# A change to a kernel

A Trainium2 kernel in Tile. Each change is traced through the code before it is run; then its result is given, and at the end why.

## The inputs

From the reference program:

~~~python
D_MODEL = 1024
BATCH = 1
SEQ = 1024
DEPTH = 1
DEC_BATCH = 8
DEC_SEQ = 4
PAST_LEN = 8192
PAGE_SIZE = 128
CONV_WIDTH = 3
W_CONV = D_MODEL
D_SG = D_MODEL
SG_CHUNK = 128
SG_GROUPS = 4
N_MEM = 256
MEM_HEADS = 4
MEM_HEAD_DIM = D_MODEL // MEM_HEADS
D_ATT = MEM_HEADS * MEM_HEAD_DIM
N_BRANCH = 3
D_FF = 2816
D_IN = 3 * W_CONV + 2 * D_SG + D_ATT + N_BRANCH * D_MODEL
EPS = 1e-6
kernel_name = "gated_branch_shortconv_sgu_memattn_convffn_step"
_first_inputs = setup_inputs
_narrow_inputs = setup_inputs
~~~

The reference program's inputs, by name, type and shape:

~~~text
x_prompt: float32 [1, 1024, 1024]
x_sample: float32 [8, 4, 1024]
mem_prompt: float32 [1, 256, 1024]
cache_conv_a: float32 [1, 8, 2, 1024]
cache_conv_ffn: float32 [1, 8, 2, 5632]
cache_mem_k: float32 [1, 8, 256, 4, 256]
cache_mem_v: float32 [1, 8, 256, 4, 256]
norm_mix_g: float32 [1, 1024]
w_in: float32 [1, 1024, 9216]
conv_a_w: float32 [1, 3, 1024]
sg_ln_g: float32 [1, 1024]
sg_w: float32 [1, 4, 128, 128]
sg_b: float32 [1, 4, 128]
norm_mem_g: float32 [1, 1024]
w_k: float32 [1, 1024, 1024]
w_v: float32 [1, 1024, 1024]
w_o: float32 [1, 1024, 1024]
norm_ffn_g: float32 [1, 1024]
w_up: float32 [1, 1024, 5632]
conv_f_w: float32 [1, 3, 5632]
conv_f_b: float32 [1, 5632]
w_down: float32 [1, 2816, 1024]
norm_final_g: float32 [1024]
~~~

## The kernel

This version passes the check below. Parts that the changes do not touch are left out, as marked.

~~~python
from collections import deque
from contextlib import ExitStack
import concourse.bass as bass
import concourse.tile as tile
from concourse import mybir
from concourse._compat import with_exitstack
from concourse.masks import make_identity
F32 = mybir.dt.float32
F32R = mybir.dt.float32r
AF = mybir.ActivationFunctionType
ALU = mybir.AluOpType
AX = mybir.AxisListType
P = 128
D = 1024
NP = 1024
NB, NS = 8, 4
T = NP + NB * NS
CH = 352
KT = 8
# ... lines 20 to 22 left out
EPS = 1e-6
SLOT = 1088
HB = 2 + NP + NB * 6
PIECES = [(c * CH + o, n) for c in range(3) for o, n in ((0, 128), (128, 128), (256, 96))]
class Slots:
    def __init__(self, pool, n, dtype, name):
        self.free = deque(
            pool.tile([P, SLOT], dtype, name=f"{name}{i}", tag=f"{name}{i}") for i in range(n)
        )
    def get(self):
        return self.free.popleft()
    def put(self, *tiles):
        self.free.extend(tiles)
def v3(t, a, b):
    return t[:, : a * b].rearrange("p (a b) -> p a b", b=b)
def f32(ap):
    return ap.bitcast(F32)
@with_exitstack
def layer_step(ctx: ExitStack, tc: tile.TileContext, I, O):
    nc = tc.nc
    mmul = nc.tensor.matmul
    x_p, x_s = I["x_prompt"][0], I["x_sample"].rearrange("b t d -> (b t) d")
    w_in, w_o, w_up, w_down = (I[n][0] for n in ("w_in", "w_o", "w_up", "w_down"))
    const = ctx.enter_context(tc.tile_pool(name="const", bufs=1))
    ring = ctx.enter_context(tc.tile_pool(name="ring", bufs=2))
    small = ctx.enter_context(tc.tile_pool(name="small", bufs=4))
    psm = ctx.enter_context(tc.tile_pool(name="psm", bufs=3, space=bass.MemoryType.PSUM))
    psa = ctx.enter_context(tc.tile_pool(name="psa", bufs=4, space=bass.MemoryType.PSUM))
    psc = ctx.enter_context(tc.tile_pool(name="psc", bufs=1, space=bass.MemoryType.PSUM))
    dram = ctx.enter_context(tc.tile_pool(name="dram", bufs=1, space=bass.MemoryType.DRAM))
    zhi = const.tile([P, KT, T], F32R, name="zhi")
    zlo = const.tile([P, KT, T], F32R, name="zlo")
    S = const.tile([P, KT, T], F32, name="S")
    ident = const.tile([P, P], F32, name="ident")
    ones = const.tile([P, P], F32, name="ones")
    fold = const.tile([P, 32], F32, name="fold")
    vec = const.tile([P, 224], F32, name="vec")
    hal_a = const.tile([P, 8, 16], F32, name="hal_a")
# ... lines 61 to 66 stand in the diff
    def col(i):
        return vec[:, i : i + 1]
    def bank(tag="aux"):
        pool = {"aux": psa, "mm": psm, "acc": psc}[tag]
        return pool.tile([P, 512], F32, name=tag, tag=tag)
    aux = deque()
    slots_left = [1]
    def weave():
        n = -(-len(aux) // slots_left[0])
# ... lines 76 to 79 left out
    def pace(n):
        slots_left[0] = n
    def drain():
        while aux:
            aux.popleft()()
    units = []
    def unit_cols(w, c0, k0=0, nk=KT, cols=P, hold=False):
        src = w[k0 * P : (k0 + nk) * P, c0 : c0 + cols]
        units.append((src.rearrange("(k p) c -> p k c", p=P), nk, cols, hold))
# ... lines 89 to 94 left out
    for n in ("w_k", "w_v"):
        for half in range(2):
            for k in range(0, KT, 2):
                unit_cols(I[n][0], half * 512, k0=k, nk=2, cols=512)
    for h in range(4):
        f0, f1 = 2 * h, 2 * h + 1
        seq = [("q", f0), ("q", f1)]
        for f in (f0, f1):
            seq += [("h", f), ("c", f), ("b", f)]
        for n in ("u", "gB", "gA", "gM"):
# ... lines 105 to 113 stand in the diff
            unit_cols(w_down, q * w, k0=j0, nk=nk, cols=w)
    for j in range(NJ):
        unit_cols(w_up, j * P)
        if j in DOWN:
            down_units(*DOWN[j])
        unit_cols(w_up, FF + j * P)
    for c in range(3):
        down_units(18, 4)
    state = {"loaded": 0, "split": 0, "used": 0}
    stage, split, kept = {}, {}, {}
    def load_unit():
        i = state["loaded"]
        if i < len(units):
            src, nk, cols, _ = units[i]
            t = ring.tile([P, nk, cols], F32, name="ws", tag="ws", bufs=3)
# ... lines 129 to 131 left out
    def split_unit():
        i = state["split"]
        if i < len(units):
            _, nk, cols, hold = units[i]
            t = stage.pop(i)
            if hold:
                kept[i] = rs.get(), rs.get()
                hi, lo = (v3(x, nk, cols) for x in kept[i])
            else:
                hi = ring.tile([P, nk, cols], F32R, name="wh", tag="wh", bufs=3)
                lo = ring.tile([P, nk, cols], F32R, name="wl", tag="wl", bufs=3)
            nc.scalar.copy(out=hi, in_=t)
            nc.vector.tensor_tensor(out=lo, in0=t, in1=f32(hi), op=ALU.subtract)
            split[i] = (hi, lo)
            state["split"] += 1
    def next_unit():
        i = state["used"]
        while state["split"] <= i:
            if state["loaded"] <= i:
                load_unit()
            split_unit()
        state["used"] += 1
        return split.pop(i)
    def ahead():
        while state["split"] < min(state["used"] + 2, state["loaded"]):
            split_unit()
        while state["loaded"] < min(state["used"] + 4, len(units)):
            load_unit()
    def three(ps, wh, wl, xh, xl, first, last):
        mmul(ps, lhsT=wh, rhs=xh, start=first, stop=False)
        mmul(ps, lhsT=wh, rhs=xl, start=False, stop=False)
        mmul(ps, lhsT=wl, rhs=xh, start=False, stop=last)
    def chunk(w, c, evac, early=None):
        wh, wl = w
        ps = bank("mm")[:, :CH]
        r = slice(c * CH, c * CH + CH)
        for k in range(KT):
            three(ps, wh[:, k, :], wl[:, k, :], zhi[:, k, r], zlo[:, k, r], k == 0, k == KT - 1)
            if k == 0 and early:
                early()
            if k == 3:
                weave()
        evac(c, r, ps)
        weave()
    def main(evac):
        w = next_unit()
        for c in range(3):
            chunk(w, c, evac, ahead if c == 0 else None)
    def rsqrt(ms, out, tmp, n):
# ... lines 181 to 191 stand in the diff
        t0, t1 = c * CH, min((c + 1) * CH, NP)
        segs = [(o[:, t0:t1], lambda k: hb[:, t0 + k : t1 + k])]
        if c == 2:
            hs = hb[:, 1026:HB].rearrange("p (b x) -> p b x", x=6)
            segs.append((o[:, NP:T].rearrange("p (b x) -> p b x", x=4), lambda k: hs[:, :, k : k + 4]))
        return segs
    def conv(c, hb, o, w0, step, first=True):
        for dst, src in segments(c, hb, o):
            if first:
                nc.vector.tensor_scalar_mul(dst, src(2), col(w0 + 2 * step))
# ... lines 202 to 237 left out
        nc.scalar.copy(out=r[: 18 * cnt, :P], in_=b[: 18 * cnt, :P])
        for dst, a, n in ((prompt, 0, 2 * cnt), (sample, 2 * cnt, 16 * cnt)):
# ... lines 240 to 243 left out
    with tc.manual_schedule():
        slots = ctx.enter_context(tc.tile_pool(name="slots", bufs=1))
        fs = Slots(slots, 8, F32, "fs")
        rs = Slots(slots, 9, F32R, "rs")
        tail_f = [slots.tile([P, 18, 4], F32, name=f"tail_f{i}") for i in range(4)]
        tail_f += [slots.tile([P, 18, 2], F32, name=f"tail_g{i}") for i in range(2)]
        held = {}
        def x_load(j):
            held[j] = fs.get()
            load_x(held[j], *PIECES[j])
# ... lines 254 to 260 stand in the diff
            a = I[name][0]
            a = a.rearrange("k (f c) -> (k f) c", c=P) if len(a.shape) == 2 else a.rearrange("(f c) -> f c", c=P)
            nc.scalar.dma_start(out=ra[at : at + n, :P], in_=a)
            at += n
        x_load(1)
        load_unit()
        x_load(2)
# ... lines 268 to 275 stand in the diff
        for base in (0, -4):
            nc.gpsimd.affine_select(
                out=fold.rearrange("p (b t) -> p b t", t=4),
# ... lines 279 to 281 left out
                base=base,
                pattern=[[-8, 8], [-1, 4]],
                channel_multiplier=1,
# ... lines 285 to 294 stand in the diff
            nc.scalar.activation(out=sq[:n, :D], in_=xt[:n, :D], func=AF.Square, accum_out=ss[:n])
            fs.put(sq)
            nc.vector.tensor_scalar(
                out=ms[:n], in0=ss[:n], scalar1=1.0 / D, scalar2=EPS, op0=ALU.mult, op1=ALU.add
            )
            rsqrt(ms, r, tmp, n)
# ... lines 301 to 307 stand in the diff
                f = 4 * half + i
                nc.tensor.transpose(bv[:, i, :], xt[:n, f * P : (f + 1) * P], ident[:n, :n])
            z = fs.get()
            zv = v3(z, 4, n)
            fr = slice(4 * half, 4 * half + 4)
            nc.vector.tensor_tensor(
                out=zv,
                in0=bv,
                in1=vec[:, g + 4 * half : g + 4 * half + 4].unsqueeze(2).to_broadcast([P, 4, n]),
# ... lines 317 to 341 stand in the diff
            def __getitem__(self, key):
                p, k, r = key
                if isinstance(k, slice):
                    return self.v[k.start // 4][p, :, r]
                return self.v[k // 4][p, k % 4, r]
        mh = [rs.get(), rs.get()]
        ml = [rs.get(), rs.get()]
        mhi, mlo = Two(mh), Two(ml)
        mem = []
        def mem_load():
            for i in range(2):
                mem.append(fs.get())
# ... lines 354 to 360 stand in the diff
        wt = rs.get()
        sgb = lng = None
        wtv = v3(wt, 4, 256)
        def prep_sg(g):
            def go():
                t = fs.get()
                nc.sync.dma_start(out=t[:, :P], in_=I["sg_w"][0, g])
                nc.gpsimd.affine_select(
                    out=t[:, :P], in_=t[:, :P], compare_op=ALU.is_ge, fill=0.0, base=0,
                    pattern=[[-1, P]], channel_multiplier=1,
                )
                sg["w", g] = t
            return go
        def prep_sg2(g):
# ... lines 375 to 392 left out
        def prep_sg3(g):
# ... lines 394 to 413 left out
        def prep_rows():
# ... lines 415 to 430 left out
            def go():
                b = bank()
                nc.tensor.transpose(b[:, : cnt * 16], t[0][: cnt * 16, :P], ident[: cnt * 16, : cnt * 16])
                nc.scalar.copy(out=dst[:, i0 : i0 + cnt, :], in_=b[:, : cnt * 16].rearrange("p (i r) -> p i r", r=16))
                fs.put(t[0])
            return [load, go]
        sg = {}
        def sgu_norm(j):
            t0, n = (j * P, P) if j < 8 else (NP, 32)
            def go_t(half):
                def go():
                    b = bank()
                    for i in range(4):
                        nc.tensor.transpose(b[:n, i * P : (i + 1) * P], S[:, 4 * half + i, t0 : t0 + n], ident)
                    if half == 0:
                        sg[j] = small.tile([P, 2, 6], F32, name="bn", tag="bn")
                    sg[j, half] = b
                    nc.vector.bn_stats(out=sg[j][:n, half, :], in_=b[:n, :])
                return go
            def go_n():
                mv = small.tile([P, 2], F32, name="mv", tag="mv")
                nc.vector.bn_aggr(out=mv[:n], in_=sg.pop(j)[:n])
                ms, r, tmp, neg = stat("ms"), stat("r"), stat("tmp"), stat("neg")
# ... lines 454 to 464 left out
                for half in range(2):
                    fr = slice(half * 512, (half + 1) * 512)
# ... lines 467 to 479 left out
        def sgu_mix(j, g):
            def go():
                p = sg["p", j, g // 2]
                b = bank()
                fr = slice(2 * g, 2 * g + 2)
                if j < 8:
                    n, t0, w = P, j * P, wtv[:, g, :]
                    bias = sgb[:, g * P : (g + 1) * P]
                else:
                    n, t0, w = 32, NP, wtsv[:32, g, :]
                    bias = sgb[:, 512 + g * 32 : 512 + (g + 1) * 32]
                bv = b[:, : 4 * n].rearrange("p (f x) -> p f x", f=2)
# ... lines 492 to 495 left out
                dst = S[:, fr, t0 : t0 + n]
# ... lines 497 to 500 left out
                if g % 2:
                    rs.put(sg.pop(("p", j, g // 2)))
            return go
        def sgu_done():
            rs.put(wt)
            fs.put(sgb, lng)
            sg["done"] = True
        sgu = []
        pend = []
        for j in range(9):
# ... lines 511 to 559 stand in the diff
            for f in range(8):
                w = next_unit()
                chunk(w, c, v_evac(f), ahead)
            if c < 2:
                drain()
        drain()
        kv = {}
        def turn_k(q):
            def go():
                b = bank()
                for i in range(2):
                    for mt in range(2):
                        f = 2 * q + i
                        nc.tensor.transpose(
                            b[:, i * 256 + mt * P : i * 256 + (mt + 1) * P], kv["w_k", mt][:, f * P : (f + 1) * P], ident
                        )
                t = fs.get()
                nc.scalar.copy(out=t[:, :512], in_=b)
                nc.scalar.dma_start(out=kT_d[2 * q : 2 * q + 2].rearrange("k p m -> p k m"), in_=v3(t, 2, NM))
                fs.put(t)
# ... lines 580 to 587 stand in the diff
            for mt in range(2):
                kv[name, mt] = fs.get()
            for half in range(2):
                hr = slice(half * 512, (half + 1) * 512)
                ps = [bank("mm"), bank("acc" if half else "mm")]
                for q in range(4):
                    wh, wl = next_unit()
                    for kk in range(2):
                        k = 2 * q + kk
                        for mt in range(2):
                            mr = slice(mt * P, (mt + 1) * P)
                            xh, xl = mhi[:, k, mr], mlo[:, k, mr]
                            first, last = k == 0, k == KT - 1
                            mmul(ps[mt], lhsT=xh, rhs=wh[:, kk, :], start=first, stop=False)
                            mmul(ps[mt], lhsT=xh, rhs=wl[:, kk, :], start=False, stop=False)
                            mmul(ps[mt], lhsT=xl, rhs=wh[:, kk, :], start=False, stop=last)
                        if kk == 0:
                            ahead()
                        weave()
                for mt in range(2):
                    t = kv[name, mt]
                    nc.scalar.copy(out=t[:, hr], in_=ps[mt])
                    if half:
                        nc.scalar.dma_start(out=dst[mt * P : (mt + 1) * P, :], in_=t[:, :D])
                        if name == "w_v":
# ... lines 613 to 619 stand in the diff
        pace(36)
        att = {}
        def att_items(h):
            qh, ql = att["q"]
# ... lines 624 to 626 left out
            def masked():
                qm = [rs.get(), rs.get()]
# ... lines 629 to 638 left out
                def go():
                    t = fs.get()
                    nc.sync.dma_start(
                        out=v3(t, 4, 256),
                        in_=src[2 * i : 2 * i + 2, :, h, :].rearrange("b (m p) d -> p (b m) d", p=P),
                    )
                    att["st", i] = t
                return go
            def turn(i, e):
# ... lines 648 to 664 left out
                def go():
                    t = att["st", i][:, e * 512 : (e + 1) * 512]
                    k = rs.get()
                    nc.scalar.copy(out=k[:, :512], in_=t)
                    nc.vector.tensor_tensor(out=k[:, 512:1024], in0=t, in1=f32(k[:, :512]), op=ALU.subtract)
                    att["k", 2 * i + e] = k
                    if e:
                        fs.put(att.pop(("st", i)))
# ... lines 673 to 745 left out
            def score(i):
                def go():
                    hi, lo = att["kv"]
# ... lines 749 to 788 left out
            def value(i):
                def go():
                    hi, lo = att["kv"]
# ... lines 792 to 814 left out
            for bb in range(8):
                items.append(parts(bb // 2, bb % 2))
                if bb:
                    items.append(against(bb - 1))
                if bb % 2 and bb // 2 + 2 < 4:
                    items.append(fetch(vc, bb // 2 + 2))
            items += [against(7), copied, kv_split, folded_o]
            items += [score(0), score(1), turn_p(0), score(2), turn_p(1), value(0), score(3), turn_p(2)]
# ... lines 823 to 863 stand in the diff
            def q_evac(f):
                dc = f % 2
                def go(c, r, ps):
                    nc.scalar.mul(out=qh[dc][:, r], in_=ps, mul=0.0625)
                    nc.vector.scalar_tensor_tensor(
                        out=ql[dc][:, r], in0=ps, scalar=0.0625, in1=f32(qh[dc][:, r]), op0=ALU.mult, op1=ALU.subtract
                    )
# ... lines 871 to 873 left out
                def go(c, r, ps):
                    nc.scalar.copy(out=hold["h", f][:, r], in_=ps)
# ... lines 876 to 879 left out
                def go(c, r, ps):
                    srcs = hb_parts(c, hb, ps)
                    hs = hf[:, r]
                    hsrc = [hs] if c < 2 else [
                        hs[:, : NP - 2 * CH], hs[:, NP - 2 * CH :].rearrange("p (b x) -> p b x", x=4)
                    ]
                    for (dst, src), hx in zip(srcs, hsrc):
                        nc.vector.tensor_tensor(out=dst, in0=src, in1=hx, op=ALU.mult)
                    conv(c, hb, hf, CA + f, 8)
                    if c == 2:
                        tails(hb, tail_a[f // 4], f % 4)
                        fs.put(hb)
                return go
            def b_evac(f):
                def go(c, r, ps):
                    t = hold["h", f]
                    nc.vector.tensor_tensor(out=t[:, r], in0=ps, in1=t[:, r], op=ALU.mult)
                return go
            def u_evac(f):
                def go(c, r, ps):
                    nc.vector.tensor_tensor(out=S[:, f, r], in0=ps, in1=S[:, f, r], op=ALU.mult)
# ... lines 901 to 906 left out
                def go(c, r, ps):
                    t = sig(ps)
                    nc.vector.tensor_tensor(out=S[:, f, r], in0=S[:, f, r], in1=t, op=ALU.mult)
                return go
            def add_evac(f, get, done):
                def go(c, r, ps):
# ... lines 913 to 918 left out
                    if done:
                        for half in range(2):
                            fr = slice(4 * half, 4 * half + 4)
# ... lines 922 to 925 left out
                        done(c)
                return go
            for i, (n, f) in enumerate(plan[h]):
                if i == 2:
                    att["q"] = (qh, ql)
                    att["f"] = f
                    items = att_items(h)
                    if h:
# ... lines 934 to 948 stand in the diff
                    ev = add_evac(f, lambda f=f: att["ym"][f % 2], wo_ready if f == 7 else None)
                else:
                    ev = {"q": q_evac, "h": h_evac, "c": c_evac, "b": b_evac, "u": u_evac, "gB": gB_evac}[n](f)
# ... lines 952 to 1000 stand in the diff
                else:
                    i = (f + c) % 3
                    sq = sqs[:, i * CH : (i + 1) * CH]
                    nc.scalar.activation(out=sq, in_=S[:, f, r], func=AF.Square)
                    eng = nc.gpsimd if f < 6 else nc.vector
                    eng.tensor_tensor(out=acc[:, r], in0=acc[:, r], in1=sq, op=ALU.add)
            return go
        pr = O["new_conv_a_prompt"][0, 0]
        sa = O["new_conv_a_sample"][0].rearrange("b k c -> (b k) c")
# ... lines 1010 to 1013 left out
        drain()
        for c in range(3):
            for f in range(4, 8):
                chunk(wo[f], c, wo_evac(f))
            drain()
# ... lines 1019 to 1025 left out
        def up_evac(j, half, hold):
# ... lines 1027 to 1035 left out
                def go():
                    a, s, (hi, lo) = hold["a"], hold["s"], act[j]
                    nc.vector.tensor_tensor(out=o[:, r], in0=o[:, r], in1=s[:, r], op=ALU.mult)
                    nc.vector.tensor_tensor(out=o[:, r], in0=o[:, r], in1=a[:, r], op=ALU.mult)
                    nc.scalar.copy(out=hi[:, r], in_=o[:, r])
                    nc.vector.tensor_tensor(out=lo[:, r], in0=o[:, r], in1=f32(hi[:, r]), op=ALU.subtract)
                    if last:
                        fs.put(s, a, o)
                return go
            def go(c, r, ps):
                for dst, src in hb_parts(c, hb, ps):
                    nc.scalar.copy(out=dst, in_=src)
                nc.scalar.activation(
                    out=o[:, r], in_=ps, func=AF.Identity, scale=col(CFW + 88 + i), bias=col(CFB + i)
                )
                conv(c, hb, o, CFW + i, 44, False)
                if c == 2:
                    tails(hb, tail_f[2 * half + j // 4 % 2 if j < 20 else 4 + half], j % 4)
                    fs.put(hb)
                if half:
# ... lines 1056 to 1065 stand in the diff
                three(ps, wh[:, k, fr], wl[:, k, fr], hi[:, r], lo[:, r], k == 0, k == nk - 1)
            f = q * (8 // nk) + fi
            nc.vector.tensor_tensor(out=S[:, f, r], in0=ps, in1=S[:, f, r], op=ALU.add)
        def down_group(j0, nk):
            for q in range(nk):
# ... lines 1071 to 1077 stand in the diff
            for j in range(j0, j0 + nk):
                rs.put(*act.pop(j))
        pf = O["new_conv_ffn_prompt"][0, 0]
        sf = O["new_conv_ffn_sample"][0].rearrange("b k c -> (b k) c")
# ... lines 1082 to 1104 stand in the diff
            aux.append(lambda i=20 + half * NJ, s=4 + half: tail_rows(tail_f[s], i, 2, pf, sf))
# ... lines 1106 to 1119 stand in the diff
                        ys[i] = fs.get()
                        sums[i] = small.tile([P, 2], F32, name="ss2", tag="ss2")
                    nc.scalar.activation(
                        out=ys[i][:n, half * 512 : (half + 1) * 512], in_=b[:n, :], func=AF.Square,
                        accum_out=sums[i][:n, half : half + 1],
                    )
                    if half:
                        nc.vector.tensor_tensor(
                            out=ms[:n, i : i + 1], in0=sums[i][:n, 0:1], in1=sums[i][:n, 1:2], op=ALU.add
                        )
                return go
            def scales(a, b):
                cols = slice(a, b)
                nc.vector.tensor_scalar(
                    out=ms[:, cols], in0=ms[:, cols], scalar1=1.0 / D, scalar2=EPS, op0=ALU.mult, op1=ALU.add
# ... lines 1135 to 1141 stand in the diff
                    nc.vector.scalar_tensor_tensor(
                        out=y, in0=b, scalar=ri, in1=gfin[:n, fr], op0=ALU.mult, op1=ALU.mult
                    )
# ... lines 1145 to 1182 stand in the diff
    "norm_ffn_g", "w_up", "conv_f_w", "conv_f_b", "w_down", "norm_final_g",
]
_OUTS = [
    ("y_prompt", (1, NP, D)),
    ("y_sample", (NB, NS, D)),
    ("new_conv_a_prompt", (1, 1, 2, D)),
# ... lines 1189 to 1195 left out
def kernel(**inputs):
# ... lines 1197 to 1200 left out
    arrays, I, O = {}, {}, {}
    for name in _INS:
        a = np.ascontiguousarray(inputs[name])
        arrays[f"in_{name}"] = a
        I[name] = nc.dram_tensor(f"in_{name}", a.shape, mybir.dt.from_np(a.dtype), kind="ExternalInput").ap()
    for name, shape in _OUTS:
        O[name] = nc.dram_tensor(f"out_{name}", shape, F32, kind="ExternalOutput").ap()
# ... lines 1208 to 1211 left out
~~~

## The check

Each version is built for the chip and then run in the instruction-level simulator with its race detector on. The run must end, and the outputs must be finite and agree with the reference within bounds. A version can fail by a data race, a semaphore race, a deadlock, NaN or inf, wrong values, a read of memory that it has not written, or a refusal by the build. The simulator fills memory that was never written with NaN and refuses most reads of bytes that still belong to an earlier tile. Tile gives a tile its slot at its first write; tiles of one tag take their slots in the order in which the code first writes them, while other ready work may be reordered; a deadlock over slots is found when the kernel is built.

## Change 1, to the kernel above

~~~diff
--- before.py
+++ after.py
@@ -61,6 +61,7 @@
     hal_f = const.tile([P, 44, 16], F32, name="hal_f")
     tail_a = [const.tile([P, 18, 4], F32, name=f"tail_a{i}") for i in range(2)]
     wtsv = const.tile([32, 4, 64], F32R, name="wts")
+    xT_d = dram.tile([3, P, KT, CH], F32, name="xT_d")
     kT_d = dram.tile([8, P, NM], F32, name="kT_d")
     v_d = dram.tile([2, P, D], F32, name="v_d")
     G_MIX, CA, G_FFN, G_MEM, CFB, CFW = 0, 8, 32, 40, 48, 92
@@ -105,9 +106,12 @@
             seq += [(n, f0), (n, f1)]
         plan.append(seq)
         for n, f in seq:
+            if (n, f) == ("gM", 7):
+                for x in range(4, 8):
+                    unit_cols(w_o, x * P, hold=True)
             unit_cols(w_in, COLS[n] + f * P)
-    for f in (4, 5, 6, 7, 0, 1, 2, 3):
-        unit_cols(w_o, f * P, hold=f > 3)
+    for f in range(4):
+        unit_cols(w_o, f * P)
     def down_units(j0, nk):
         w = 1024 // nk
         for q in range(D // w):
@@ -181,11 +185,47 @@
         nc.scalar.activation(out=out[:n], in_=ms[:n], func=AF.Sqrt)
         nc.vector.reciprocal(out=out[:n], in_=out[:n])
         nc.vector.tensor_tensor(out=tmp[:n], in0=out[:n], in1=out[:n], op=ALU.mult)
-        nc.vector.tensor_tensor(out=tmp[:n], in0=tmp[:n], in1=ms[:n], op=ALU.mult)
-        nc.vector.tensor_scalar(
-            out=tmp[:n], in0=tmp[:n], scalar1=-0.5, scalar2=1.5, op0=ALU.mult, op1=ALU.add
+        nc.vector.scalar_tensor_tensor(
+            out=tmp[:n], in0=tmp[:n], scalar=-0.5, in1=ms[:n], op0=ALU.mult, op1=ALU.mult
         )
-        nc.vector.tensor_tensor(out=out[:n], in0=out[:n], in1=tmp[:n], op=ALU.mult)
+        nc.vector.scalar_tensor_tensor(
+            out=out[:n], in0=tmp[:n], scalar=1.5, in1=out[:n], op0=ALU.add, op1=ALU.mult
+        )
+    def column_norm(c, g, sums, lo_eng, done=None):
+        r = slice(c * CH, (c + 1) * CH)
+        ms, t, y = (small.tile([P, 3], F32, name=n, tag=n, bufs=2) for n in ("ms3", "tmp3", "y3"))
+        tmp = fs.get()
+        rows = []
+        def total():
+            sums(ms)
+            nc.vector.tensor_scalar(out=ms, in0=ms, scalar1=1.0 / D, scalar2=EPS, op0=ALU.mult, op1=ALU.add)
+            rsqrt(ms, y, t, P)
+        def spread():
+            b = bank()
+            for i in range(3):
+                n = PIECES[3 * c + i][1]
+                mmul(
+                    b[:, i * P : i * P + n], lhsT=y[:n, i : i + 1].to_broadcast([n, P]), rhs=ident[:n, :n],
+                    start=True, stop=True,
+                )
+            rows.append(b)
+        def scale(f):
+            def go():
+                z = tmp[:, (f % 3) * CH : (f % 3 + 1) * CH]
+                nc.vector.scalar_tensor_tensor(
+                    out=z, in0=S[:, f, r], scalar=col(g + f), in1=rows[0][:, :CH], op0=ALU.mult, op1=ALU.mult
+                )
+                nc.scalar.copy(out=zhi[:, f, r], in_=z)
+                lo_eng(f).tensor_tensor(out=zlo[:, f, r], in0=z, in1=f32(zhi[:, f, r]), op=ALU.subtract)
+                if f == 7:
+                    fs.put(tmp)
+                    if done:
+                        done()
+            return go
+        nc.gpsimd.memset(ms, 1.0)
+        return total, spread, [scale(f) for f in range(8)]
+    def either(f):
+        return nc.gpsimd if f % 2 else nc.vector
     def stat(name):
         return small.tile([P, 1], F32, name=name, tag=name)
     def segments(c, hb, o):
@@ -254,7 +294,7 @@
         one = small.tile([P, 1], F32, name="one", tag="one", bufs=1)
         nc.gpsimd.memset(one, 1.0)
         nc.scalar.activation(out=one, in_=one, func=AF.Sqrt)
-        ra, rb = fs.get(), fs.get()
+        ra = fs.get()
         x_load(0)
         at = 0
         for name, n in (("norm_mix_g", 8), ("conv_a_w", 24), ("norm_ffn_g", 8), ("norm_mem_g", 8), ("conv_f_b", 44)):
@@ -268,8 +308,8 @@
         load_unit()
         load_unit()
         cfw = I["conv_f_w"][0].rearrange("k (f c) -> (k f) c", c=P)
-        nc.scalar.dma_start(out=rb[:66, :P], in_=cfw[:66])
-        nc.scalar.dma_start(out=rb[:66, P : 2 * P], in_=cfw[66:])
+        nc.scalar.dma_start(out=ra[:66, P : 2 * P], in_=cfw[:66])
+        nc.scalar.dma_start(out=ra[:66, 2 * P : 3 * P], in_=cfw[66:])
         make_identity(nc, ident)
         nc.gpsimd.memset(ones, 1.0)
         nc.gpsimd.memset(fold, 0.0)
@@ -285,10 +325,10 @@
             )
         def late_consts():
             b = bank()
-            nc.tensor.transpose(b[:, 0:66], rb[:66, :P], ident[:66, :66])
-            nc.tensor.transpose(b[:, 66:132], rb[:66, P : 2 * P], ident[:66, :66])
+            nc.tensor.transpose(b[:, 0:66], ra[:66, P : 2 * P], ident[:66, :66])
+            nc.tensor.transpose(b[:, 66:132], ra[:66, 2 * P : 3 * P], ident[:66, :66])
             nc.vector.tensor_copy(out=vec[:, 92:224], in_=b[:, :132])
-            fs.put(rb)
+            fs.put(ra)
         def norm_scale(xt, n, eng):
             sq = fs.get()
             ss, ms, r, tmp = stat("ss"), stat("ms"), stat("r"), stat("tmp")
@@ -301,7 +341,7 @@
             eng.tensor_scalar(
                 out=xt[:n, :D], in0=xt[:n, :D], scalar1=r[:n], scalar2=1.0, op0=ALU.mult, op1=ALU.mult
             )
-        def norm_half(xt, n, half, g, hi, lo, t0, eng=nc.gpsimd):
+        def norm_half(xt, n, half, g, hi, lo, t0):
             b = bank()
             bv = b[:, : 4 * n].rearrange("p (f t) -> p f t", t=n)
             for i in range(4):
@@ -317,25 +357,40 @@
                 op=ALU.mult,
             )
             nc.scalar.copy(out=hi[:, fr, t0 : t0 + n], in_=zv)
-            def rest():
-                eng.tensor_tensor(
-                    out=lo[:, fr, t0 : t0 + n], in0=zv, in1=f32(hi[:, fr, t0 : t0 + n]), op=ALU.subtract
-                )
-                fs.put(z)
-            return rest
-        def x_scale(j, eng):
-            return lambda: norm_scale(held[j], PIECES[j][1], eng)
-        def x_half(j, half, eng=nc.gpsimd, later=None):
-            def go():
-                t0, n = PIECES[j]
-                rest = norm_half(held[j], n, half, G_MIX, zhi, zlo, t0, eng)
-                if half:
-                    fs.put(held.pop(j))
-                if later is None:
-                    rest()
-                else:
-                    later.append(rest)
-            return go
+            nc.gpsimd.tensor_tensor(
+                out=lo[:, fr, t0 : t0 + n], in0=zv, in1=f32(hi[:, fr, t0 : t0 + n]), op=ALU.subtract
+            )
+            fs.put(z)
+        def x_prep(c, copy):
+            js = range(3 * c, 3 * c + 3)
+            ss = small.tile([P, 3], F32, name="ssx", tag="ssx", bufs=2)
+            free = slice(2 * CH, 2 * CH + 256)
+            def square(i):
+                def go():
+                    n = PIECES[js[i]][1]
+                    nc.scalar.activation(
+                        out=S[:n, 0:4, free], in_=v3(held[js[i]], 4, 256)[:n], func=AF.Square,
+                        accum_out=ss[:n, i : i + 1],
+                    )
+                return go
+            def sums(ms):
+                for i, n in ((slice(0, 2), P), (slice(2, 3), CH - 256)):
+                    nc.vector.tensor_copy(out=ms[:n, i], in_=ss[:n, i])
+            def turn(f):
+                def go():
+                    b = bank()
+                    at = 0
+                    for j in js:
+                        n = PIECES[j][1]
+                        nc.tensor.transpose(b[:, at : at + n], held[j][:n, f * P : (f + 1) * P], ident[:n, :n])
+                        at += n
+                    copy(out=S[:, f, c * CH : (c + 1) * CH], in_=b[:, :CH])
+                    if f == 7:
+                        for j in js:
+                            fs.put(held.pop(j))
+                        nc.scalar.dma_start(out=xT_d[c], in_=S[:, :, c * CH : (c + 1) * CH])
+                return go
+            return [square(i) for i in range(3)], [turn(f) for f in range(8)], sums
         class Two:
             def __init__(self, ts):
                 self.v = [v3(t, 4, NM) for t in ts]
@@ -354,7 +409,7 @@
                 nc.sync.dma_start(out=mem[i][:, :D], in_=I["mem_prompt"][0, i * P : (i + 1) * P, :])
         def mem_half(i, half):
             def go():
-                norm_half(mem[i], P, half, G_MEM, mhi, mlo, i * P)()
+                norm_half(mem[i], P, half, G_MEM, mhi, mlo, i * P)
                 if half:
                     fs.put(mem[i])
             return go
@@ -511,49 +566,55 @@
             a = sgu_norm(j)
             sgu += a[:2] + pend[:2] + [a[2]] + pend[2:]
             pend = [sgu_mix(j, g) for g in range(4)]
-        sgu += pend + [sgu_done]
+        sgu += [lambda: None] * 3 + pend + [sgu_done]
         def v_evac(f):
             def go(c, r, ps):
                 nc.scalar.copy(out=S[:, f, r], in_=ps)
             return go
-        x_scale(0, nc.vector)()
+        squares, turns, sums = x_prep(0, nc.scalar.copy)
+        total, spread, scales = column_norm(0, G_MIX, sums, either)
+        for go in squares:
+            go()
         b = bank()
         nc.tensor.transpose(b[:, 0:92], ra[:92, :P], ident[:92, :92])
         nc.vector.tensor_copy(out=vec[:, :92], in_=b[:, :92])
-        fs.put(ra)
-        x_scale(1, nc.gpsimd)()
-        x_scale(2, nc.gpsimd)()
-        rest = []
-        x_half(0, 0, nc.vector, rest)()
-        x_half(1, 0, nc.vector, rest)()
-        rest[0]()
-        x_half(2, 0, nc.gpsimd, rest)()
-        rest[1]()
-        rest[2]()
-        split_unit()
-        x_half(0, 1, nc.vector, rest)()
-        x_half(1, 1, nc.vector, rest)()
-        rest[3]()
-        x_half(2, 1, nc.gpsimd, rest)()
-        rest[4]()
-        rest[5]()
+        turns[0]()
+        turns[1]()
+        total()
+        turns[2]()
+        spread()
+        for f in range(8):
+            scales[f]()
+            if f + 3 < 8:
+                turns[f + 3]()
+            if f == 1:
+                split_unit()
         for j in range(3, 6):
             x_load(j)
         cf = I["cache_conv_ffn"][0].rearrange("b k c -> (b k) c")
         ca = I["cache_conv_a"][0].rearrange("b k c -> (b k) c")
         hals = [prep_hal(ca, 0, 8, hal_a)] + [prep_hal(cf, i, min(8, 44 - i), hal_f) for i in range(0, 44, 8)]
         todo = [[], [], []]
-        todo[0] = [x_scale(3, nc.gpsimd), x_scale(4, nc.gpsimd), x_half(3, 0), x_half(3, 1), x_scale(5, nc.gpsimd)]
-        todo[0] += [mem_load, x_half(4, 0), x_half(4, 1), late_consts, x_half(5, 0), x_half(5, 1)]
-        todo[0].insert(4, lambda: x_load(6))
-        todo[0] += [lambda: x_load(7), lambda: x_load(8), x_scale(6, nc.gpsimd)]
-        todo[1] = [x_scale(7, nc.gpsimd), x_half(6, 0), x_half(6, 1), x_scale(8, nc.gpsimd)]
-        todo[1] += [x_half(7, 0), x_half(7, 1), prep_rows, prep_sg(0), x_half(8, 0), prep_sg(1), x_half(8, 1)]
-        for g in range(4):
-            todo[1] += [prep_sg2(g)] + ([prep_sg(g + 2)] if g < 2 else []) + [prep_sg3(g)]
-        todo[2] = [lambda i=i: norm_scale(mem[i], P, nc.gpsimd) for i in range(2)]
-        todo[2] += sgu[:2] + [mem_half(0, 0), mem_half(0, 1)] + sgu[2:4] + [mem_half(1, 0), mem_half(1, 1)] + sgu[4:18]
-        sgu = sgu[18:]
+        for c in (1, 2):
+            squares, turns, sums = x_prep(c, nc.scalar.copy)
+            def start(c=c, sums=sums, later=todo[c - 1]):
+                total, spread, scales = column_norm(c, G_MIX, sums, either)
+                total()
+                aux.extend([lambda: None, spread, scales[0]])
+                for f in range(1, 8):
+                    aux.append(scales[f])
+                aux.extend(then[c])
+            todo[c - 1] += squares + [turns[0], turns[1], start] + turns[2:]
+        then = {
+            1: [late_consts] + [lambda j=j: x_load(j) for j in range(6, 9)],
+            2: [mem_load],
+        }
+        todo[1][3:3] = [prep_rows, prep_sg(0), prep_sg(1)]
+        todo[1] += [prep_sg2(0), prep_sg2(1), prep_sg3(0), prep_sg(2), prep_sg3(1), prep_sg(3)]
+        todo[1] += [prep_sg2(2), prep_sg2(3), prep_sg3(2), prep_sg3(3)]
+        todo[2] = [lambda i=i: norm_scale(mem[i], P, nc.gpsimd) for i in range(2)] + sgu[:3]
+        todo[2] += [mem_half(0, 0), mem_half(0, 1), sgu[3], mem_half(1, 0), mem_half(1, 1)] + sgu[4:14]
+        sgu = sgu[14:]
         for c in range(3):
             aux.extend(todo[c])
             pace(16)
@@ -580,8 +641,8 @@
                 if q == 3:
                     fs.put(kv.pop(("w_k", 0)), kv.pop(("w_k", 1)))
             return go
-        aux.extend([hals[0][0]] + sgu[:12] + [hals[0][1]] + sgu[12:24])
-        sgu = sgu[24:]
+        aux.extend([hals[0][0]] + sgu[:10] + [hals[0][1]] + sgu[10:20])
+        sgu = sgu[20:]
         pace(32)
         for name, out in (("w_k", "new_mem_k"), ("w_v", "new_mem_v")):
             dst = O[out][0, 0].rearrange("m h d -> m (h d)")
@@ -613,7 +674,7 @@
                             nc.scalar.dma_start(out=v_d[mt], in_=t[:, :D])
                             fs.put(kv.pop((name, mt)))
                 if name == "w_k":
-                    aux.extend([turn_k(2 * half), turn_k(2 * half + 1)])
+                    aux.extend([lambda: None, turn_k(2 * half), turn_k(2 * half + 1)])
         drain()
         rs.put(*mh, *ml)
         aux.extend(sgu)
@@ -823,41 +884,16 @@
             items += [value(1), turn_p(3), value(2), value(3)]
             return items
         wo = {}
-        turned = [0, 0, 0]
         def wo_take(f):
             def go():
                 wo[f] = next_unit()
                 ahead()
             return go
-        def start_wo():
-            for j in range(5):
-                x_load(j)
-        def turn_x(j, half):
-            def go():
-                t0, n = PIECES[j]
-                if j not in held:
-                    x_load(j)
-                b = bank()
-                bv = b[:, : 4 * n].rearrange("p (f t) -> p f t", t=n)
-                for i in range(4):
-                    f = 4 * half + i
-                    nc.tensor.transpose(bv[:, i, :], held[j][:n, f * P : (f + 1) * P], ident[:n, :n])
-                nc.scalar.copy(out=S[:, 4 * half : 4 * half + 4, t0 : t0 + n], in_=bv)
-                turned[j // 3] += 1
-                if half:
-                    fs.put(held.pop(j))
-                    if j + 5 < 9:
-                        x_load(j + 5)
-            return go
         def wo_ready(c):
-            if c == 0:
-                for f in (4, 5, 6, 7):
-                    aux.append(wo_take(f))
-            for i in range(3):
-                aux.extend([turn_x(3 * c + i, 0), turn_x(3 * c + i, 1)])
-            if c == 2:
-                aux.extendleft([lambda: None] * 2)
-            pace(4 if c < 2 else 6)
+            def x_back():
+                nc.scalar.dma_start(out=S[:, :, c * CH : (c + 1) * CH], in_=xT_d[c])
+            aux.extend([lambda: None] * 2 + [x_back])
+            pace(3)
         for h in range(4):
             qh, ql = [rs.get(), rs.get()], [rs.get(), rs.get()]
             hold = {}
@@ -934,15 +970,17 @@
                         aux.extend(x[0] for x in hals[2 * h - 1 : 2 * h + 1])
                         items[10:10] = [x[1] for x in hals[2 * h - 1 : 2 * h + 1]]
                     aux.extend(items)
-                    pace(68)
+                    pace(62)
                 if n == "u" and h == 0:
                     while not sg.get("done"):
                         aux.popleft()()
-                if n == "gM" and f % 2 == 0:
+                if n == "gM":
                     drain()
-                    rs.put(*qh, *ql)
-                    if h == 3:
-                        start_wo()
+                    if f % 2 == 0:
+                        rs.put(*qh, *ql)
+                    if f == 6:
+                        aux.extend(wo_take(x) for x in range(4, 8))
+                        pace(5)
                 if n == "gA":
                     ev = add_evac(f, lambda f=f: hold["h", f], None)
                 elif n == "gM":
@@ -952,49 +990,20 @@
                 main(ev)
         acc, sqs = fs.get(), fs.get()
         def norm2(c):
-            r = slice(c * CH, (c + 1) * CH)
-            tmp = fs.get()
-            ms, t, y = (small.tile([P, 3], F32, name=n, tag=n, bufs=2) for n in ("ms3", "tmp3", "y3"))
-            rows = []
-            def total():
+            def sums(ms):
                 b = bank()
                 for i in range(3):
                     t0, n = PIECES[3 * c + i]
                     mmul(b[:n, i : i + 1], lhsT=acc[:, t0 : t0 + n], rhs=ones[:, 0:1], start=True, stop=True)
                 for i, n in ((slice(0, 2), P), (slice(2, 3), CH - 256)):
-                    nc.vector.tensor_scalar(
-                        out=ms[:n, i], in0=b[:n, i], scalar1=1.0 / D, scalar2=EPS, op0=ALU.mult, op1=ALU.add
-                    )
-                rsqrt(ms, y, t, P)
-            def spread():
-                b = bank()
-                for i in range(3):
-                    n = PIECES[3 * c + i][1]
-                    mmul(
-                        b[:, i * P : i * P + n], lhsT=y[:n, i : i + 1].to_broadcast([n, P]), rhs=ident[:n, :n],
-                        start=True, stop=True,
-                    )
-                rows.append(b)
-            def scale(f):
-                def go():
-                    z = tmp[:, (f % 3) * CH : (f % 3 + 1) * CH]
-                    nc.vector.scalar_tensor_tensor(
-                        out=z, in0=S[:, f, r], scalar=col(G_FFN + f), in1=rows[0][:, :CH], op0=ALU.mult, op1=ALU.mult
-                    )
-                    nc.scalar.copy(out=zhi[:, f, r], in_=z)
-                    eng = nc.gpsimd if f % 2 else nc.vector
-                    eng.tensor_tensor(out=zlo[:, f, r], in0=z, in1=f32(zhi[:, f, r]), op=ALU.subtract)
-                    if f == 7:
-                        fs.put(tmp)
-                        if c == 2:
-                            fs.put(acc, sqs)
-                return go
-            nc.gpsimd.memset(ms[96:, 2:3], 1.0)
-            return [lambda: None, total, lambda: None, spread] + [scale(f) for f in range(8)]
+                    nc.vector.tensor_copy(out=ms[:n, i], in_=b[:n, i])
+            total, spread, scales = column_norm(
+                c, G_FFN, sums, either, (lambda: fs.put(acc, sqs)) if c == 2 else None
+            )
+            no = lambda: None
+            return [no, no, total, no, no, no, spread] + scales
         def wo_evac(f):
             def go(c, r, ps):
-                while turned[c] < 6:
-                    aux.popleft()()
                 nc.vector.tensor_tensor(out=S[:, f, r], in0=ps, in1=S[:, f, r], op=ALU.add)
                 if f == 0:
                     nc.scalar.activation(out=acc[:, r], in_=S[:, f, r], func=AF.Square)
@@ -1056,10 +1065,9 @@
                     nc.scalar.activation(out=hold["s"][:, r], in_=o[:, r], func=AF.Sigmoid)
                     aux.append(gate(r, c == 2))
             return go
-        def down(w, q, j0, nk, fi, c):
+        def down(w, q, j0, nk, fi, r):
             wh, wl = w
-            ps = bank("mm")[:, :CH]
-            r = slice(c * CH, (c + 1) * CH)
+            ps = bank("mm")[:, : r.stop - r.start]
             for k in range(nk):
                 hi, lo = act[j0 + k]
                 fr = slice(fi * P, (fi + 1) * P)
@@ -1071,7 +1079,7 @@
                 w = next_unit()
                 for fi in range(8 // nk):
                     for c in range(3):
-                        down(w, q, j0, nk, fi, c)
+                        down(w, q, j0, nk, fi, slice(c * CH, (c + 1) * CH))
                         if fi == 0 and c == 0:
                             ahead()
                         weave()
@@ -1082,23 +1090,27 @@
         for j in range(NJ):
             hold = {}
             if j == 0:
-                wa, ea = next_unit(), up_evac(0, 0, hold)
-                ahead()
-                wg, eg = next_unit(), up_evac(0, 1, hold)
-                for c in range(2):
-                    chunk(wa, c, ea)
-                    if c == 1:
-                        drain()
-                    chunk(wg, c, eg)
-                chunk(wa, 2, ea)
-                chunk(wg, 2, eg, ahead)
+                hold1 = {}
+                first = []
+                for x, half, hd in ((0, 0, hold), (0, 1, hold), (1, 0, hold1)):
+                    first.append((next_unit(), up_evac(x, half, hd)))
+                    for c in range(2):
+                        chunk(first[-1][0], c, first[-1][1], ahead if c == 0 and len(first) < 3 else None)
+                drain()
+                for i, (w, ev) in enumerate(first):
+                    chunk(w, 2, ev, ahead if i else None)
             else:
                 for half in range(2):
+                    if j == 1:
+                        hold = hold1
+                        if half == 0:
+                            continue
                     main(up_evac(j, half, hold))
                     if j in DOWN and half == 0:
                         down_group(*DOWN[j])
-            pace(1)
             if j % 4 == 3:
+                aux.extend([lambda: None] * 2)
+                pace(3)
                 for half in range(2):
                     aux.append(lambda i=j - 3 + half * NJ, s=2 * half + j // 4 % 2: tail_rows(tail_f[s], i, 4, pf, sf))
         for half in range(2):
@@ -1106,14 +1118,15 @@
         gfin = fs.get()
         nc.sync.dma_start(out=gfin[:, :D], in_=I["norm_final_g"].partition_broadcast(P))
         nc.scalar.activation(out=one, in_=one, func=AF.Sqrt)
-        def finish(c):
+        def finish(a0, a1, end):
+            rows = [(t, min(P, NP - t)) if t < NP else (t, T - NP) for t in range(a0, a1, P)]
             banks, ys, sums = {}, {}, {}
-            ms, r, tmp = (small.tile([P, 3], F32, name=n, tag=n, bufs=2) for n in ("ms3", "tmp3", "y3"))
+            ms, r, tmp = (small.tile([P, 4], F32, name=n, tag=n, bufs=2) for n in ("ms4", "tmp4", "y4"))
             nc.gpsimd.memset(ms, 1.0)
             def turn(i, half):
                 def go():
-                    t0, n = PIECES[3 * c + i]
-                    b = banks[i, half] = bank("mm" if c == 2 and half else "aux")
+                    t0, n = rows[i]
+                    b = banks[i, half] = bank("mm" if end and half else "aux")
                     for k in range(4):
                         nc.tensor.transpose(b[:n, k * P : (k + 1) * P], S[:, 4 * half + k, t0 : t0 + n], ident)
                     if i not in ys:
@@ -1135,7 +1148,7 @@
                 )
                 rsqrt(ms[:, cols], r[:, cols], tmp[:, cols], P)
             def out(i, half, dve):
-                t0, n = PIECES[3 * c + i]
+                t0, n = rows[i]
                 fr = slice(half * 512, (half + 1) * 512)
                 y, b, ri = ys[i][:n, fr], banks.pop((i, half))[:n, :], r[:n, i : i + 1]
                 if dve:
@@ -1145,38 +1158,39 @@
                 else:
                     nc.scalar.activation(out=y, in_=b, func=AF.Copy, scale=ri)
                     nc.gpsimd.tensor_tensor(out=y, in0=y, in1=gfin[:n, fr], op=ALU.mult)
-                m = min(n, NP - t0)
-                nc.sync.dma_start(out=O["y_prompt"][0, t0 : t0 + m, fr], in_=y[:m])
-                if m < n:
-                    nc.sync.dma_start(out=O["y_sample"].rearrange("b t d -> (b t) d")[:, fr], in_=y[m:n])
+                dst = O["y_prompt"][0, t0 : t0 + n] if t0 < NP else O["y_sample"].rearrange("b t d -> (b t) d")
+                (nc.sync if dve else nc.scalar).dma_start(out=dst[:, fr], in_=y)
                 if half:
                     fs.put(ys.pop(i))
-            return turn, scales, out
+            return len(rows), turn, scales, out
+        ends = ((0, 384), (640, T), (384, 640))
         pace(4)
-        for c in range(3):
-            turn, scales, out = finish(c)
+        for a0, a1 in ends:
+            end = a0 == 384
+            n, turn, scales, out = finish(a0, a1, end)
             for q in range(4):
                 w = next_unit()
                 for fi in range(2):
-                    down(w, q, 18, 4, fi, c)
+                    down(w, q, 18, 4, fi, slice(a0, a1))
                     if fi == 0:
                         ahead()
                     weave()
-                if c == 2 and q == 1:
-                    aux.extend(turn(i, 0) for i in range(3))
+                if end and q == 1:
+                    aux.extend(turn(i, 0) for i in range(n))
                     pace(4)
-            if c < 2:
-                for i in range(3):
+            if not end:
+                for i in range(n):
                     aux.extend([turn(i, 0), turn(i, 1)])
                     aux.append(lambda i=i, scales=scales: scales(i, i + 1))
                     aux.append(lambda i=i, out=out: (out(i, 0, True), out(i, 1, True)))
                 pace(8)
         drain()
-        for i in range(3):
+        for i in range(2):
             turn(i, 1)()
-        scales(0, 3)
-        for i, half, dve in ((0, 0, True), (0, 1, False), (1, 0, True), (1, 1, False), (2, 0, True), (2, 1, True)):
-            out(i, half, dve)
+        scales(0, 2)
+        for i in range(2):
+            out(i, 0, True)
+            out(i, 1, i == 1)
 _INS = [
     "x_prompt", "x_sample", "mem_prompt", "cache_conv_a", "cache_conv_ffn", "cache_mem_k", "cache_mem_v",
     "norm_mix_g", "w_in", "conv_a_w", "sg_ln_g", "sg_w", "sg_b", "norm_mem_g", "w_k", "w_v", "w_o",
~~~

### Trace

1. The hunks, in order.
- `xT_d`: new DRAM tile [3, 128, 8, 352].
- Unit list: w_o units 4..7 (hold) move in front of ("gM", 7); w_o 0..3 follow the plan.
- `rsqrt` is fused; `column_norm` is new (tags ms3, tmp3, y3, one fs slot, one aux bank).
- `rb` is folded into `ra`, which `late_consts` frees.
- `norm_half` loses its deferred part; `x_prep` replaces `x_scale`/`x_half`, with scratch in S columns 704..960.
- Start-up, `todo` lists, sgu split points and no-op spacers change.
- `turn_x`/`start_wo` go; `x_back` reloads S from `xT_d`; pace 62 replaces 68.
- `norm2` uses `column_norm`.
- `down` takes a slice; the j == 0 block of the up loop now interleaves three units.
- `finish` works on row ranges; tags ms4, tmp4, y4.

2. `rsqrt`: tmp = (out² · -0.5) · ms, then out = (tmp + 1.5) · out. This is the same Newton step. Operands are SBUF fp32 on VectorE, and `tmp` is each time written by the line above.

3. `ra`: the first loads fill `ra[:92, :P]`; cfw fills `ra[:66, 128:256]` and `[256:384]`, inside 1088 columns. `late_consts` transposes those two ranges and only then puts `ra` back. No byte is shared.

4. Does the scratch in S damage data? `square` writes S[:n, 0:4, 704:960]. For c = 1 it runs from `todo[0]`, before c = 2's turns; for c = 2 its squares precede `turns[0]` in `todo[1]`. v_evac reaches columns 704 and up only in the c = 2 pass, after `drain()`. Closed by list order.

5. Unwritten partitions: `ss` column 2 has 96 rows written, and `sums` copies `ss[:96, 2:3]`. Rows 96..127 of ms come from `nc.gpsimd.memset(ms, 1.0)`, issued inside `column_norm` before `total`. `spread` reads y[:n] only, filling 128 + 128 + 96 = 352 columns. No unwritten read appears.

6. fs count at start-up: ra, three x, one tmp = 5 of 8; x 3..5 load after `turns[7]` (reached at f = 4) frees x 0..2. In `todo[1]`: three x, two sg tiles, one tmp, and sgb and lng from `prep_rows`, make 8 if it takes only those two; its body is left out.

7. Aux banks at start-up: `rows[0]` stays live while turns 3..7 each take one bank and release it after their copy. Four slots, one held; the slots come from a free pool, so the rest suffice.

8. `xT_d`: `turn(7)` stores S[:, :, c range] after all eight copies of that c. `x_back` loads the same shape. It is appended by `wo_ready(c)`, called from `done(c)` after the last gM evacuation, and the `drain()` before the f = 4..7 w_o chunks runs all three before any `wo_evac` adds into S. Tile orders the DRAM write and read.

9. Held w_o units and rs (9 tiles). `ahead` splits up to used + 2, so gA 7's main splits w_o 4: two tiles while qh/ql hold four. With 62 slots at six weaves per main, attention items run out in gA 6 (slots 61 to 66), before gA 7. The gM 6 pass returns four, then takes bring w_o to eight. 8 ≤ 9. Non-held wh tiles: gM 6, gM 7, w_o 0, three of `bufs=3`. Closed.

10. The j == 0 block. Number its units 0 (wa), 1 (wg), 2 (the j = 1 unit), 3, ... and take `bufs=3` for tags "wh" and "wl". After the last w_o main, split = 2, loaded = 4.
 - First trip: `next_unit` gives 0, used = 1, len(first) = 1. `ahead` in chunk 0: split goes to min(3, 4) = 3, loaded to 5. wh tiles: units 0, 1, 2. All three slots are taken.
 - Second trip: used = 2, len(first) = 2, and the condition `len(first) < 3` still holds. `ahead`: `while state["split"] < min(used + 2, loaded)` is 3 < min(4, 5), so `split_unit()` writes a fourth wh for unit 3 (`nc.scalar.copy(out=hi, in_=t)`).
 - Which slot may it take? Unit 0's last reader is `chunk(w, 2, ev, ...)` in the second loop; likewise units 1 and 2. None has been issued.

11. Can the fourth wh simply wait? The ScalarE queue is strict FIFO (the Trainium skill, on engine queue depths), and the block is under `manual_schedule()`. Behind this copy on ScalarE stand `up_evac`'s copy `nc.scalar.copy(out=dst, in_=src)` and its Identity activation for wg's chunk 0, and these release that chunk's "mm" bank (three exist). PE must issue wg chunk 0, wg chunk 1 and unit 2's two chunks, four bank requests, before unit 0's chunk 2. Those banks are freed only by ScalarE reads behind the blocked copy. Further, any norm2 scales that the `drain()` still holds for c = 2 write zhi with `nc.scalar.copy`, also behind it. So the copy waits on PE, and PE waits on ScalarE.

12. Does the earlier form show the count is tight? There, one `ahead` came after wa, and the next came inside `chunk(wg, 2, eg, ahead)`, when unit 0's last reads were already written. The new second trip has no such reads behind it. An escape would need the builder to move later ScalarE work past the blocked copy; `manual_schedule` stands against that.

13. Remaining places. The j = 1 second half uses hold1 and skips half 0, consistent. `up_evac`'s fs takes are in left-out lines, so whether three evacuators fit beside acc, sqs and tmp cannot be decided. `finish`: ranges 0..384 and 640..1056 and 384..640 cover all rows; 640..1056 has rows 640, 768, 896 and the 32 sample rows, four columns of ms4; widths 384, 416, 256 fit one bank. Its memset covers ms.

14. Forecast. The fault met first is the slot cycle of steps 10 and 11: four live wh tiles in three slots, with the release behind the blocked ScalarE queue. It follows from printed counts on the written order and should be found as a deadlock at build. A shortage of fs tiles at the same place is possible but rests on unseen lines. Only reordering by the builder would save the version.

Verdict before the run: it deadlocks (chance of passing: 17 in 100).

### Result

The version deadlocked.

~~~text
DeadlockException: Deadlock detected!
Tile ws_10492 (needed by I-10493, InstDMACopy from kernel.py::133) is waiting for a slot of tag 'ws' (without tag= or offset=, a tile's tag is its name) of pool 'ring' (bufs=3); all of that tag's slots are held by ws_10218, ws_10303, ws_9698.
Tile wh_10299 (needed by I-10301, InstTensorCopy from kernel.py::147) is waiting for a slot of tag 'wh' (without tag= or offset=, a tile's tag is its name) of pool 'ring' (bufs=3); all of that tag's slots are held by wh_10214, wh_9604, wh_9694.
Tile mm_10421 (needed by I-10422, InstMatmult from kernel.py::165) is waiting for a slot of tag 'mm' (without tag= or offset=, a tile's tag is its name) of pool 'psm' (bufs=3); all of that tag's slots are held by mm_10295, mm_10343, mm_10392.
If the tiles on a line above must be live at the same time, raise bufs= for their tag or give some of them another tag.
  line 1222, in kernel: with tile.TileContext(nc) as tc:
~~~

## Trying a fix

Step 10 found it: wh_10299 is unit 3's copy at line 147, and wh_9604, wh_9694, wh_10214 are units 0 to 2. Step 11's banks are mm_10295, mm_10343, mm_10392, with mm_10421 waiting. The second trip must not split ahead; waiting ws_10492 is a later load.

~~~diff
--- before.py
+++ after.py
@@ -1096,5 +1096,5 @@
                     first.append((next_unit(), up_evac(x, half, hd)))
                     for c in range(2):
-                        chunk(first[-1][0], c, first[-1][1], ahead if c == 0 and len(first) < 3 else None)
+                        chunk(first[-1][0], c, first[-1][1], ahead if c == 0 and len(first) < 2 else None)
                 drain()
                 for i, (w, ev) in enumerate(first):
~~~

Only units 0, 1 and 2 are split before the second loop. Its first `ahead`, at i == 1, splits units 3 and 4: unit 0 is fully read, and unit 1 needs only the rest of a chunk whose bank is already held, so TensorE can finish it. Loads stop at unit 4 until then. The risk is a hidden fault: whether norm2's items for c == 1 are issued before wa's chunk 1 rests on left-out lines. Chance of passing: 77 in 100.

The patched version passed the check.

The pass confirms that withholding `ahead` from the second trip suffices in the check; the patched version was not run on a chip. It cures the fault. It gives up the second trip's load of unit 5 and split of unit 3, which come at i = 1 instead. The "must" in the cause holds for `bufs=3`; a fourth slot was not tried. The safety of the double split at i = 1 was not tested alone.

## Why change 1 failed

The rule is that a tile's slot comes free only after its last reader, so under `manual_schedule()` a prefetch that finds every slot of its tag taken may be written only where the last reader of the slot it is to take does not depend on work queued behind the prefetch. It follows from the slot rules of the check and from `manual_schedule()`, which keeps the written order on ScalarE's strict FIFO queue (the Trainium skill). Before the change, the block's second `ahead` stood in `chunk(wg, 2, eg, ahead)`, after `chunk(wa, 2, ea)` had written unit 0's last reads.

On a chip. The build stops while the instructions are being ordered, so no program exists and nothing reaches a chip.

The trace in hindsight. The forecast was right, and by the real cause. Steps 10 and 11 decided it.

Step 8 gives a false reason in "before any `wo_evac` adds into S": `if f == 0:` seeds `acc`, to which the quoted loop over f = 4..7 adds, so `wo_evac(0)` must already have run before that loop and the `drain()` in front of it. What puts `x_back` before it is the pacing of `aux` or left-out lines; the patched version keeps this part and passes, so it is not a fault that the check finds. Step 6 rested on the left-out body of `prep_rows`, step 13 on unseen `fs` takes. The patched version keeps those lines and builds, so neither `fs` doubt is a fault.

To carry over. When a loop is reordered so that several prefetched tiles stay live together, recount at each prefetch call the tiles whose last reader is still unwritten against `bufs`, and see what stands behind the blocked write on its in-order queue.
